# A change to a kernel

A Trainium2 kernel in raw Bass. Each change is traced through the code before it is run; then its result is given, and at the end why.

## The inputs

From the reference program:

~~~python
D_MODEL = 1024
BATCH = 1
SEQ = 256
DEPTH = 2
HGRN_HEADS = 8
HGRN_EXPAND = 128
HGRN_VDIM = 128
HGRN_KEY_WIDTH = HGRN_HEADS * HGRN_EXPAND
HGRN_VAL_WIDTH = HGRN_HEADS * HGRN_VDIM
HGRN_SCALE = HGRN_EXPAND ** -0.5
CHUNK = 64
F_MIN = 1e-6
CONV_CH = D_MODEL
CONV_K = 3
D_FF = 2816
N_EXPERTS = 8
TOP_K = 2
EPS = 1e-6
N_DENSE = (DEPTH + 1) // 2
N_MOE = DEPTH // 2
IN_SPLITS = (HGRN_KEY_WIDTH, HGRN_KEY_WIDTH, HGRN_VAL_WIDTH, HGRN_VAL_WIDTH,
             CONV_CH, CONV_CH, CONV_CH, D_MODEL, D_MODEL)
IN_WIDTH = sum(IN_SPLITS)
N_BRANCH = 4
BRANCH_W = 256
GM_GROUPS = 4
GM_CHUNK = 128
GM_GD = BRANCH_W // GM_GROUPS
POOL_WINDOWS = (2, 4, 8, 16)
POOL_GD = BRANCH_W // len(POOL_WINDOWS)
ATT_HEADS = 4
ATT_HD = BRANCH_W // ATT_HEADS
IDX_HEADS = 4
IDX_HD = 32
TOPK_MAX = 256
Q_BLOCK = 128
REL_BUCKETS = 32
REL_MAX_DIST = 128
CONV_K_2 = 31
IN_COLS = 2 * BRANCH_W + 4 * BRANCH_W + IDX_HEADS * IDX_HD + IDX_HD + IDX_HEADS + 2 * BRANCH_W + N_BRANCH * D_MODEL
def setup_inputs(seed=0):
    out = dict(first_inputs(seed))
    for name, value in second_inputs(seed + 1).items():
        if name != "x":
            out[name + "_2"] = value
    return out
def setup_inputs(seed=0):
    import zlib
    import numpy as np
    out = dict(_drawn_inputs(seed))
    spreads = {}
    factors = {'lower_bounds': 2.685, 'gm_v_g_2': 3.052, 'conv_ln_b_2': 4.691, 'conv_b_2': 3.182}
    for name, (base, spread) in spreads.items():
        noise = np.random.default_rng([zlib.crc32(name.encode()), seed]).standard_normal(out[name].shape)
        drawn = base * np.exp(spread * noise) if base else spread * noise
        out[name] = __import__('jax').numpy.asarray(drawn.astype(out[name].dtype))
    for name, factor in factors.items():
        out[name] = (out[name] * factor).astype(out[name].dtype)
    return out
~~~

## The kernel

This version passes the check below. Parts that the changes do not touch are left out, as marked.

~~~python
from contextlib import ExitStack, contextmanager
import numpy as np
import concourse.bass as bass
from concourse import mybir
F32 = mybir.dt.float32
F32R = mybir.dt.float32r
U8 = mybir.dt.uint8
I32 = mybir.dt.int32
ALU = mybir.AluOpType
ACT = mybir.ActivationFunctionType
AX = mybir.AxisListType.X
P = 128
S = 256
# ... lines 14 to 25 left out
BW = 256
REST = 164
TOPK = 64
REL_BUCKETS = 32
# ... lines 30 to 47 left out
GATHERED = {0: (0,), 1: (1, 2), 3: (3, 4), 5: (5, 6), 7: (7,)}
# ... lines 49 to 53 left out
class Tiles:
# ... lines 55 to 63 left out
    def up(self, name, event=None, n=1):
        s = self.prefix + name
        self.count[s] = self.count.get(s, 0) + n
        if event:
            self.events[event] = (s, self.count[s])
        return self.sem(s), n
    def at(self, event):
        s, v = self.known.get(event, (None, 1)) if self.known is not None else ("first_pass", 1)
        assert s, event
        return self.sem(s), v
# ... lines 74 to 93 left out
    def memory(self):
# ... lines 95 to 105 left out
        ], [
# ... lines 107 to 112 left out
            ("XEH", [P, KT, 2, P], F32R), ("XEL", [P, KT, 2, P], F32R),
# ... lines 114 to 121 left out
        self.SG_, self.GN_, self.XEH, self.XEL, self.PM, self.PT, self.YH = (z[n] for n in ("SG_", "GN_", "XEH", "XEL", "PM", "PT", "YH"))
# ... lines 123 to 138 left out
        ], [
            ("RB", [P, NT, 4, S], F32),
# ... lines 141 to 147 left out
        ], [
            ("pad2", [P, 4834], F32), ("bias_tmp", [P, 1028], F32),
        ])
        self.mcum, self.masks, self.E1, self.KQ, self.LFH, self.LFL, self.SM = (b[n] for n in ("mcum", "masks", "E1", "KQ", "LFH", "LFL", "SM"))
        self.SC, self.mload, self.RB, self.MP, self.WS, self.PW, self.pc2 = (b[n] for n in ("SC", "mload", "RB", "MP", "WS", "PW", "pc2"))
        self.gvb, self.ones, self.ones1, self.mask_load, self.GP, self.bias_tmp = (b[n] for n in ("gvb", "ones", "ones1", "mask_load", "GP", "bias_tmp"))
# ... lines 154 to 158 left out
        self.ps = self.stack.enter_context(self.nc.psum_tensor("ps", [P, 8, CW], F32))
# ... lines 160 to 175 left out
        at = (SQ if n % 2 == 0 else SF) * SEG
        return self.Z[:, at:at + 2 * CW].rearrange("p (i c) -> p i c", i=2)
    def head(self, s, h):
        at = s * SEG + (h // 4) * (NT * CW) + (h % 4) * P
# ... lines 180 to 186 left out
        at = S - P * t
        return self.skew[h, at:at + P * (2 * S - 1)].rearrange("(p l) -> p l", p=P)[:, 0:S]
class Engine:
    def __init__(self, eng, k):
        self.eng, self.k = eng, k
        self.n, self.shift, self.limit = 0, 0, N_SLABS
        self.early, self.owed, self.finish = 0, 0, None
    def branch_rows(self, k):
        Z = k.Z2[:].rearrange("p (n t c) -> p n t c", t=NT, c=CW)
# ... lines 196 to 203 left out
        eng, name = self.eng, type(self).__name__
        eng.br_cmp(self.more, 0, on_true=name + "_after", on_false=name + "_second", comp_op="IS_EQ").branch_hint(self.hint)
# ... lines 206 to 230 left out
class Sync(Engine):
# ... lines 232 to 241 left out
    def program(self):
# ... lines 243 to 249 left out
        sp.wait_ge(*k.at("e.flag"))
# ... lines 251 to 265 left out
class Scalar(Engine):
# ... lines 267 to 302 left out
    def norm_in(self, tag, gain):
# ... lines 304 to 310 left out
        if tag == "e.n":
            act.activation(k.XN[:, 0, :], k.X[:, 0, :], ACT.Square, accum_out=k.ss[:, 0:1]).then_inc(*k.up("act_step"))
            act.wait_ge(*k.now("act_step"))
            act.activation(k.rsin[:, 0:1], k.ss[:, 0:1], ACT.Sqrt, scale=1.0 / D, bias=k.eps).then_inc(*k.up("act_step", "e.n.rms0"))
# ... lines 315 to 320 left out
        for t in range(1 if tag == "e.n" else 0, NT):
            if tag == "g10n":
                act.wait_ge(*k.at(f"fin.out{t}1"))
            act.activation(k.XN[:, t, :], k.X[:, t, :], ACT.Square, accum_out=k.ss[:, t:t + 1]).then_inc(*k.up("act_step"))
        act.wait_ge(*k.now("act_step"))
        part = slice(1 if tag == "e.n" else 0, NT)
        act.activation(k.rsin[:, part], k.ss[:, part], ACT.Sqrt, scale=1.0 / D, bias=k.eps).then_inc(*k.up("act_step", f"{tag}.rms"))
    def exp_bounds(self, T):
        act, k = self.eng, self.k
        act.wait_ge(*k.at(T + "lbe"))
        act.activation(k.lb_e, k.lb_e, ACT.Exp).then_inc(*k.up("act_step", T + "lbx"))
# ... lines 332 to 334 left out
    def first_group(self, l, n):
        act, k = self.eng, self.k
        T, (s, g) = f"m{l}.", first_groups(l)[n]
# ... lines 338 to 341 left out
        if s == SF:
            if g == 0:
                act.mul(k.nrs, k.rsin, -1.0).then_inc(*k.up("act_step"))
            for t in range(NT):
                act.activation(to[:, t], src[:, t], ACT.Sigmoid, scale=k.rsin[:, t:t + 1])
            if g == 0:
                act.wait_ge(*k.now("act_step"))
# ... lines 349 to 358 left out
        bank = 2 * (n % 2)
# ... lines 360 to 396 left out
    def head_out(self, T, it):
        act, k = self.eng, self.k
        for b in range(2):
            h = 2 * it + b
            act.wait_ge(*k.at(f"{T}av{b}.{it}"))
            act.activation(k.head(SV, h), k.ps[:, 6 + b, 0:2 * P].rearrange("p (t c) -> p t c", t=NT), ACT.Copy).then_inc(*k.up("act_step"))
            for t in range(NT):
                col = 8 * (h // 4) + 4 * t + h % 4
                act.wait_ge(*k.now("act_step"))
                act.activation(k.SC[:, b], k.ps[:, 6 + b, t * P:(t + 1) * P], ACT.Square, accum_out=k.oss[:, col:col + 1]).then_inc(*k.up("act_step", f"{T}o{b}.{it}"))
# ... lines 407 to 416 left out
    def mixer1(self, l):
        act, k = self.eng, self.k
        T = f"m{l}."
# ... lines 420 to 424 left out
        act.activation(k.seg(SF), k.seg(SF), ACT.Ln).then_inc(*k.up("act_step", T + "logf"))
# ... lines 426 to 450 left out
        act.activation(k.orn, k.oss, ACT.Sqrt, scale=1.0 / P, bias=k.eps).then_inc(*k.up("act_step", T + "orms"))
        act.wait_ge(*k.at(T + "ev1.2"))
        act.activation(k.seg(SGO), k.seg(SGO), ACT.Silu).then_inc(*k.up("act_step", T + "g"))
        self.hi()
        act.wait_ge(*k.at(T + "ev2.3"))
        act.activation(k.seg(SGB), k.seg(SGB), ACT.Sigmoid).then_inc(*k.up("act_step", T + "gb"))
        self.hi()
        gw = k.pcols[:, l * LCOLS + 16:l * LCOLS + 17]
        self.turned(T + "o", lambda i: gw, bank0=4)
        self.hi()
        act.wait_ge(*k.at(T + "ev0.3"))
        act.activation(k.seg(SGA), k.seg(SGA), ACT.Sigmoid).then_inc(*k.up("act_step", T + "ga"))
        self.hi(2)
        self.turned(T + "ya", None, KT // 2, 0, 4, k.CVH)
        self.hi(2)
        self.turned(T + "yb", None, KT // 2, KT // 2, 6, k.CVH)
        self.hi(3)
        if l:
            self.root_table()
        self.hi()
    def gate(self, T, g, tiles, norm):
        act, k = self.eng, self.k
        r = g % 3
        act.wait_ge(*k.at(f"{T}.mm{g}"))
        if norm:
            src = k.ps[:, 2 * r:2 * r + NT, :]
            if g == 0:
                act.wait_ge(*k.at(f"{norm}.rs"))
            act.activation(k.SG[:, r, 0], src[:, 0, 0:S], ACT.Silu, scale=k.rsin[:, 0:1])
            act.activation(k.SG[:, r, 1], src[:, 1, 0:S], ACT.Silu, scale=k.rsin[:, 1:2]).then_inc(*k.up("act_gate", f"{T}.sg{g}"))
        else:
            act.activation(k.SG_[:, r:r + 1], k.ps[:, r:r + 1, 0:S], ACT.Silu).then_inc(*k.up("act_gate", f"{T}.sg{g}"))
    def turn(self, T, g, tiles):
        act, k = self.eng, self.k
        act.wait_ge(*k.at(f"{T}.tp{g}"))
        GH, src = (k.GH, k.ps[:, 6:8, 0:S]) if tiles == NT else (k.GH_, k.ps[:, 3, 0:S].rearrange("p (a b) -> p a b", a=2))
        act.activation(GH[:, 2 * g:2 * g + 2, :], src, ACT.Copy).then_inc(*k.up("act_split", f"{T}.gh{g}"))
    def up(self, T, tiles, norm=None, after_first=None):
        for g in range(FF_GROUPS):
            self.hi_pair()
            if g:
                self.turn(T, g - 1, tiles)
            self.gate(T, g, tiles, norm)
            if g < NT and after_first:
                after_first(g)
    def down(self, T, tiles, between=None):
        for j in range(FT // 2):
            if j == FT // 2 - 1 and self.finish:
                self.finish(0)
            self.hi()
            if j == 0:
                self.turn(T, FF_GROUPS - 1, tiles)
            if between:
                between(j)
    def ffn1(self):
        k = self.k
        self.norm_in("f0n", lambda i: k.pcols[:, 8 + i:9 + i])
        self.up("f0", NT, "f0n")
        self.exp_bounds("m1.")
        self.down("f0", NT)
    def gathered(self, T, e, c):
        act, k = self.eng, self.k
        if len(GATHERED[e]) == 2:
            if c % 2:
                b = c // 2
                act.wait_ge(*k.at(f"{T}.ga{e}.{c}"))
                act.activation(k.XEH[:, 2 * b:2 * b + 2], k.ps[:, 6 + b % 2, :].rearrange("p (a i b) -> p a i b", a=2, i=2),
                               ACT.Copy).then_inc(*k.up("act_split", f"{T}.xh{e}.{b}"))
        elif c % 4 == 3:
            b = c // 4
            act.wait_ge(*k.at(f"{T}.ga{e}.{c}"))
            act.activation(k.XEH[:, 4 * b:4 * b + 4, 0], k.ps[:, 6 + b, :].rearrange("p (a b) -> p a b", a=4), ACT.Copy).then_inc(*k.up("act_split", f"{T}.xh{e}.{b}"))
    def rows_high(self):
        act, k = self.eng, self.k
        act.wait_ge(*k.at("e.xn"))
        act.activation(k.XNH, k.XN[:], ACT.Copy).then_inc(*k.up("act_split", "e.xnh"))
    def place(self, T, e, j):
        act, k = self.eng, self.k
        U = f"{T}.e{e}"
        if j == 1:
            if e:
                act.wait_ge(*k.at(f"{T}.sc{e - 1}.1"))
                act.wait_ge(*k.at(f"{T}.e{e - 1}.yl"))
            act.wait_ge(*k.at(f"{U}.ptp"))
            act.activation(k.PT[:], k.ps[:, 3, 0:S], ACT.Copy)
# ... lines 536 to 548 stand in the diff
            self.gathered(T, 0, c)
        for e in range(NE):
# ... lines 551 to 557 stand in the diff
            self.down(U, 1, lambda j: self.place(T, e, j))
            act.wait_ge(*k.at(f"{U}.down"))
            if e < NE - 1:
                act.activation(k.YH[:], flat(k.ps[:, 4:6, :]), ACT.Copy, scale=k.gslot).then_inc(*k.up("act_split", f"{U}.yh"))
                continue
            for h in range(2):
                part = slice(h * CW, (h + 1) * CW)
                act.activation(k.YH[:, part], k.ps[:, 4 + h, :], ACT.Copy, scale=k.gslot).then_inc(*k.up("act_split", f"{U}.yh{h}"))
    def moe(self):
        act, k = self.eng, self.k
        self.norm_in("e.n", lambda i: k.pcols[:, LCOLS + 8 + i:LCOLS + 9 + i])
# ... lines 569 to 574 stand in the diff
        with self.overflow():
            act.wait_ge(*k.at("x.end_pe"))
            act.wait_ge(*k.at("x.end_dve"))
            with self.again():
                self.hi(LEAD)
                self.experts("x2")
            act.wait_ge(*k.at("x2.end_pe"))
            act.wait_ge(*k.at("x2.end_dve"))
        self.root_table()
    def final_roots(self):
        act, k = self.eng, self.k
        for t in range(NT):
            act.wait_ge(*k.at("x.end_dve" if t else "x.end_dve0"))
            act.activation(k.XN[:, t, :], k.X[:, t, :], ACT.Square, accum_out=k.ss[:, t:t + 1]).then_inc(*k.up("act_step"))
            act.wait_ge(*k.now("act_step"))
            act.activation(k.rs[:, t:t + 1], k.ss[:, t:t + 1], ACT.Sqrt, scale=1.0 / D, bias=k.eps).then_inc(*k.up("act_step", f"fin.rms{t}"))
    def post(self, T, t, ready, src, junk, root=1.0):
        act, k = self.eng, self.k
        if t == 0:
            self.root_table()
        act.wait_ge(*k.at(f"{ready}{t}"))
        act.activation(junk, src(t), ACT.Square, accum_out=k.ss[:, t:t + 1]).then_inc(*k.up("act_step", f"{T}.ss{t}"))
        act.wait_ge(*k.now("act_step"))
        bias = k.eps if root == 1.0 else k.eps4
        act.activation(k.rs[:, t:t + 1], k.ss[:, t:t + 1], ACT.Sqrt, scale=root * root / D, bias=bias).then_inc(*k.up("act_step", f"{T}.rms{t}"))
    def ff2(self, T, col):
        k = self.k
        gains = k.fin_gain if T == "g10" else k.pc2[:, col:col + KT]
        self.norm_in(T + "n", lambda i: gains[:, i:i + 1])
        self.up(T, NT, T + "n")
        junk = k.SG[:, 0:2].rearrange("p r t c -> p (r t c)")
        self.finish = lambda t: self.post(T + "p", t, T + ".down", lambda t: flat(k.ps[:, 4 * t:4 * t + 2, :]), junk, 2.0)
        self.down(T, NT)
    def wide_group(self, T, n):
        act, k = self.eng, self.k
        g, src = ORDER2[n], k.ps[:, 2 * (n % 2):2 * (n % 2) + NT, :]
        Z = k.Z2[:].rearrange("p (n t c) -> p n t c", t=NT, c=CW)
        act.wait_ge(*k.at(f"{T}w{n}.mm"))
        for t in range(NT):
            r = k.rsin[:, t:t + 1]
            if g == 3:
                act.activation(Z[:, g, t, 0:BW], src[:, t, 0:BW], ACT.Copy, scale=r)
                e = act.activation(Z[:, g, t, BW:], src[:, t, BW:], ACT.Sigmoid, scale=r)
            else:
                e = act.activation(Z[:, g, t], src[:, t], ACT.Gelu_apprx_tanh if g == 0 else ACT.Copy if g < 4 else ACT.Sigmoid, scale=r)
        e.then_inc(*k.up("act_evac", f"{T}z{g}"))
    def attend_exp(self, T, t):
        act, k = self.eng, self.k
        act.wait_ge(*k.at(f"{T}lm{t}"))
        for h in range(4):
            row = k.LG[:, h, 0:(t + 1) * P]
            e = act.activation(row, row, ACT.Exp, bias=k.small[:, 100 + h:101 + h], accum_out=k.small[:, 104 + h:105 + h])
        e.then_inc(*k.up("act_step", f"{T}ex{t}"))
    def attend_probs(self, T, t):
        act, k = self.eng, self.k
        act.wait_ge(*k.at(f"{T}sr{t}"))
        for h in range(4):
            row = k.LG[:, h, 0:(t + 1) * P]
            e = act.activation(row, row, ACT.Copy, scale=k.small[:, 104 + h:105 + h])
        e.then_inc(*k.up("act_step", f"{T}p{t}"))
    def attend_turned(self, T, t):
        act, k = self.eng, self.k
        act.wait_ge(*k.at(f"{T}pT{t}"))
        for s in range(t + 1):
            e = act.activation(probs(k)[:, s, :, t * P:(t + 1) * P], k.ps[:, 4 + s, :].rearrange("p (h q) -> p h q", h=4), ACT.Copy)
        e.then_inc(*k.up("act_evac", f"{T}pt{t}"))
    def mixer2(self, l):
        act, k = self.eng, self.k
        T = f"x{l}m."
        ps, pc, sm, rs = k.ps, k.pc2, k.small, k.rsin
        HP, CA, CB, QT, KTT, QI = k.HP, k.CA, k.CB, k.QT, k.KTT, k.QI
        Z = k.Z2[:].rearrange("p (n t c) -> p n t c", t=NT, c=CW)
        V = Z[:, 0, :, BW:]
        REL = flat(k.XN[:]).rearrange("p (h c) -> p h c", h=4)
        steps = iter(range(24))
        def main():
            n = next(steps)
            self.hi()
            if n % 2:
                self.wide_group(T, n // 2)
# ... lines 655 to 683 left out
        for t in range(NT):
            act.activation(CB[:, 1, :], V[:, t, :], ACT.Square, accum_out=ss[:, t:t + 1]).then_inc(*k.up("act_step"))
            act.wait_ge(*k.now("act_step"))
        act.activation(vr, ss, ACT.Sqrt, scale=1.0 / BW, bias=k.eps).then_inc(*k.up("act_step", T + "vr"))
# ... lines 688 to 724 left out
        act.activation(CB[:, 0, :], ps[:, 7, 0:S], ACT.Sqrt, scale=1.0 / BW, bias=k.eps).then_inc(*k.up("act_step", T + "sd"))
# ... lines 726 to 729 left out
        for c in range(2):
            act.activation(CA[:, c, :], CA[:, c, :], ACT.Silu, scale=pc[:, 88 + c:89 + c], bias=pc[:, 90 + c:91 + c]).then_inc(*k.up("act_step", T + "conv"))
# ... lines 732 to 762 left out
class Vector(Engine):
# ... lines 764 to 771 left out
        slot, at = self.slot(), self.place_of()
# ... lines 773 to 791 left out
    def rest_tile(self, tag, t, gain, pairs=range(KT // 2)):
        dve, k = self.eng, self.k
        banks = ENTRY[tag][1 + t]
        for p in pairs:
# ... lines 796 to 855 left out
        both = s.rearrange("p (o c) -> p o c", o=1).broadcast_to([P, 2, KT])
# ... lines 857 to 933 left out
        at = slice(4 * g, 4 * g + 4)
# ... lines 935 to 938 left out
        T = f"m{l}."
        c0, ps, pc = l * LCOLS, k.ps, k.pcols
# ... lines 941 to 1024 left out
    def up(self, T, tiles, norm=None, after_first=None):
        for g in range(FF_GROUPS):
            self.lo(2)
            if g:
                self.turn(T, g - 1, tiles)
            self.gate(T, g, tiles, norm)
            if g < NT and after_first:
                after_first(g)
    def down(self, T, tiles, between=None):
# ... lines 1034 to 1060 left out
    def gathered(self, T, e, c):
        dve, k = self.eng, self.k
        if len(GATHERED[e]) == 2:
            if c % 2:
                b = c // 2
                dve.wait_ge(*k.at(f"{T}.xh{e}.{b}"))
                dve.tensor_tensor(k.XEL[:, 2 * b:2 * b + 2], k.ps[:, 6 + b % 2, :].rearrange("p (a i b) -> p a i b", a=2, i=2),
                                  k.XEH[:, 2 * b:2 * b + 2], ALU.subtract).then_inc(*k.up("dve_split", f"{T}.xl{e}.{b}"))
        elif c % 4 == 3:
            b = c // 4
            dve.wait_ge(*k.at(f"{T}.xh{e}.{b}"))
            dve.tensor_tensor(k.XEL[:, 4 * b:4 * b + 4, 0], k.ps[:, 6 + b, :].rearrange("p (a b) -> p a b", a=4), k.XEH[:, 4 * b:4 * b + 4, 0],
                              ALU.subtract).then_inc(*k.up("dve_split", f"{T}.xl{e}.{b}"))
    def scatter(self, T, e, t):
        dve, k = self.eng, self.k
        dve.wait_ge(*k.at(f"{T}.sc{e}.{t}"))
        dve.tensor_tensor(k.X[:, t, :], flat(k.ps[:, 4 + 2 * t:6 + 2 * t, :]), k.X[:, t, :], ALU.add).then_inc(*k.up("dve_x", f"{T}.add{e}.{t}"))
# ... lines 1078 to 1089 left out
    def experts(self, T, POS, gates=None):
# ... lines 1091 to 1097 left out
        for e in range(NE):
            U = f"{T}.e{e}"
            if U == f"x.e{NE - 2}":
                self.hint = dve.mark_branch_hint_location()
            self.up(U, 1, None, (lambda t: self.scatter(T, e - 1, t)) if e else None)
            if U == f"x.e{NE - 1}":
                dve.wait_ge(*k.at("e.flag"))
                self.more = dve.value_load(k.mo[0:1, 230:231].bitcast(I32), min_val=0, max_val=1)
            self.down(U, 1, lambda j: self.place(T, e, j, POS))
            if e < NE - 1:
                dve.wait_ge(*k.at(f"{U}.yh"))
                dve.scalar_tensor_tensor(out=k.YL[:], in0=flat(k.ps[:, 4:6, :]), scalar=k.gslot, in1=k.YH[:], op0=ALU.mult, op1=ALU.subtract).then_inc(*k.up("dve_split", f"{U}.yl"))
                continue
            for h in range(2):
                part = slice(h * CW, (h + 1) * CW)
                dve.wait_ge(*k.at(f"{U}.yh{h}"))
                dve.scalar_tensor_tensor(out=k.YL[:, part], in0=k.ps[:, 4 + h, :], scalar=k.gslot, in1=k.YH[:, part], op0=ALU.mult,
                                         op1=ALU.subtract).then_inc(*k.up("dve_split", f"{U}.yl{h}"))
        for t in range(NT):
            self.scatter(T, NE - 1, t)
# ... lines 1118 to 1122 left out
    def first_max(self, src, m, onehot):
        dve, k = self.eng, self.k
        A, TM, RI = k.hot(1), k.mo[:, 292:294], k.small[:, 144:152]
# ... lines 1126 to 1140 left out
    def bias_rows(self):
        dve, k = self.eng, self.k
        rbt = k.bias_tmp[0:REL_BUCKETS, 0:4]
        rbb = k.bias_tmp[0:REL_BUCKETS, 4 + 2 * S:4 + 4 * S].rearrange("p (h l) -> p h l", h=4)
        dve.wait_ge(*k.at("rbt"))
        dve.tensor_copy(rbb, rbt.rearrange("p (h o) -> p h o", o=1).broadcast_to([REL_BUCKETS, 4, P])).then_inc(*k.up("dve_step", "rbb"))
    def moe(self):
        dve, k = self.eng, self.k
        ps, mo, rs = k.ps, k.mo, k.rsin
# ... lines 1150 to 1187 left out
        def gates():
# ... lines 1189 to 1198 left out
            self.step(ts(FLAG, CNT[:, 0:1], float(P), None, ALU.is_gt), "e.flag")
# ... lines 1200 to 1236 left out
    def attend_logits(self, T, t, l):
# ... lines 1238 to 1245 left out
        for r in range(2):
            dve.scalar_tensor_tensor(out=LG[:, r:4:2, :], in0=k.ps[:, 6 + r, :].rearrange("p (b c) -> p b c", b=2)[:, :, 0:keys], scalar=0.125,
                                     in1=k.RB[:, t, r:4:2, 0:keys], op0=ALU.mult, op1=ALU.add).then_inc(*k.up("dve_step", f"{T}lg{t}"))
# ... lines 1249 to 1285 left out
    def gated(self, T, n, t, ready, into, event):
        dve, k = self.eng, self.k
        bank, gate = 2 * (n % 2) + 4 * t, 4 + 2 * n
        Z = k.Z2[:].rearrange("p (n t c) -> p n t c", t=NT, c=CW)
# ... lines 1290 to 1298 left out
    def mixer2(self, l):
        dve, k = self.eng, self.k
        T = f"x{l}m."
        ps, pc, sm = k.ps, k.pc2, k.small
        HP, CA, CB, SCO = k.HP, k.CA, k.CB, k.SCO
        Z = k.Z2[:].rearrange("p (n t c) -> p n t c", t=NT, c=CW)
        U, V, A, GT = Z[:, 0, :, 0:BW], Z[:, 0, :, BW:], Z[:, 3, :, 0:BW], Z[:, 3, :, BW:]
# ... lines 1306 to 1359 left out
        dve.tensor_tensor(U, U, V, ALU.mult).then_inc(*k.up("dve_gate", T + "g"))
# ... lines 1361 to 1383 left out
        for n, src in enumerate((k.WRK[:], k.KTT[:], k.QT[:], CA[:])):
            dve.wait_ge(*k.at(f"{T}xh{n}"))
            dve.tensor_tensor(k.XL[:, 2 * n:2 * n + 2, :], src, k.XH[:, 2 * n:2 * n + 2, :], ALU.subtract).then_inc(*k.up("dve_split", f"{T}xl{n}"))
# ... lines 1387 to 1436 left out
class Tensor(Engine):
    def slab(self, terms, event=None):
        pe, k = self.eng, self.k
        slot, at = self.slot(), self.place_of()
        pe.wait_ge(k.of("act_hi"), 2 * self.n + 2)
        for ps, xh, xl, cols, first, last in terms:
            pe.matmul(ps, xh, k.whi[:, slot, cols], start=first, stop=False)
            pe.matmul(ps, xl, k.whi[:, slot, cols], start=False, stop=False)
        pe.wait_ge(k.of("dve_lo"), 2 * self.n + 2)
        for ps, xh, xl, cols, first, last in terms:
# ... lines 1447 to 1449 left out
    def pair(self, first, second, events, split=None, between=None, early=None):
# ... lines 1451 to 1456 left out
        for t in range(NT):
            for s, terms in enumerate((first, second)):
                half = len(terms) // 2
                for i in range(0, half, 2):
# ... lines 1461 to 1468 left out
                    for ps, xh, xl, cols, first_of, last_of in two:
                        pe.matmul(ps, xh, k.whi[:, slots[s], cols], start=first_of, stop=False)
                        pe.matmul(ps, xl, k.whi[:, slots[s], cols], start=False, stop=False)
# ... lines 1472 to 1475 left out
                    for ps, xh, xl, cols, first_of, last_of in two:
# ... lines 1477 to 1483 left out
    def columns(self, half, bank, XH, XL, tiles=NT, step=1):
# ... lines 1485 to 1509 left out
    def busy(self, n):
        pe, k = self.eng, self.k
        for _ in range(n):
            pe.matmul(k.ps[:, 1, :], k.XH[:, 0, 0:P], flat(k.XH[:, 0:2, :]), start=True, stop=True)
# ... lines 1514 to 1531 left out
    def project(self, event, bank, step=1, split=None, XH=None, XL=None, between=None):
# ... lines 1533 to 1552 left out
        g, bank = n // 2, 2 * ((3 * it + j) % 2)
# ... lines 1554 to 1615 left out
        T = f"m{l}."
# ... lines 1617 to 1651 left out
        pe.wait_ge(*k.at(T + "ev1.3"))
        self.project(T + "b.mm0", 0, split=T + "cv", XH=k.CVH, XL=k.CVL)
        pe.wait_ge(*k.at(T + "ev2.3"))
        self.project(T + "b.mm1", 2, XH=k.CVH, XL=k.CVL, split=T + "cv", between=lambda: self.turned(
            T + "o", [T + "on0"], lambda i, t: O[:, i // 4, t, (i % 4) * P:(i % 4 + 1) * P], bank0=4, ready2=[T + "on1"]))
        pe.wait_ge(*k.at(T + "b.ev0"))
        self.project(T + "a.mm0", 0, split=T + "o")
        pe.wait_ge(*k.at(T + "b.ev1"))
        self.project(T + "a.mm1", 2, split=T + "o", between=lambda: self.turned(T + "ya", [T + "merged0"], y(0), KT // 2, 4))
        pe.wait_ge(*k.at(T + "ya1.l"))
        self.slab(self.columns(0, 0, k.CVH, k.CVL))
        self.turned(T + "yb", [T + "merged1"], y(1), KT // 2, 6)
        self.slab(self.columns(0, 2, k.CVH, k.CVL))
        pe.wait_ge(*k.at(T + "yb1.l"))
        self.leave("e.n" if l else "f0n", self.columns(1, 0, k.CVH, k.CVL), self.columns(1, 2, k.CVH, k.CVL), (T + "w2.mm0", None, T + "w2.mm1"))
    def turn(self, T, g, tiles):
        pe, k = self.eng, self.k
        r = g % 3
        GN, turned = (k.GN[:, r], k.ps[:, 6:8, 0:S]) if tiles == NT else (k.GN_[:, r:r + 1], k.ps[:, 3, 0:S].rearrange("p (a b) -> p a b", a=2))
        pe.wait_ge(*k.at(f"{T}.gn{g}"))
        if g:
            pe.wait_ge(*k.at(f"{T}.gl{g - 1}"))
        for fb in range(2):
            for t in range(tiles):
                mm = pe.transpose(turned[:, fb, t * P:(t + 1) * P], GN[:, t, fb * P:(fb + 1) * P], k.ident[:])
        mm.then_inc(*k.up("pe_turn", f"{T}.tp{g}"))
    def up(self, T, tiles, norm=None, after_first=None, second=None, XH=None, XL=None):
        pe, k = self.eng, self.k
        if tiles == NT:
            XH, XL = k.XH, k.XL
        for g in range(FF_GROUPS):
            if g >= 3:
                pe.wait_ge(*k.at(f"{T}.gn{g - 3}"))
            if norm and g == 0:
                self.enter(norm, self.columns(0, 0, XH, XL), self.columns(1, 0, XH, XL), (None, f"{T}.mm0"))
            for half in range(2 if g or not norm else 0):
                if second and g == 0 and half:
                    pe.wait_ge(*k.at(second))
                self.slab(self.columns(half, tiles * (g % 3), XH, XL, tiles), f"{T}.mm{g}" if half else None)
            if g:
                self.turn(T, g - 1, tiles)
            if g < NT and after_first:
                after_first(g)
    def down(self, T, tiles, between=None, then=None):
        pe, k = self.eng, self.k
        GH, GL, banks = (k.GH, k.GL, ((0, 1), (4, 5))) if tiles == NT else (k.GH_, k.GL_, ((4, 5),))
        n = FT // 2
        for j in range(n):
            if j == 0:
                pe.wait_ge(*k.at(f"{T}.gn{FF_GROUPS - 2}"))
                pe.wait_ge(*k.at(f"{T}.gl0"))
            elif j == FF_GROUPS - 2 or j == FF_GROUPS - 1:
                pe.wait_ge(*k.at(f"{T}.gl{j}"))
                if tiles == NT and j == FF_GROUPS - 2:
                    pe.wait_ge(*k.at(f"{T}.gl{j + 1}"))
                    self.leave(then, self.rows(j, n, GH, GL, banks), self.rows(j + 1, n, GH, GL, banks), (f"{T}.down0", None, f"{T}.down1"))
                if tiles == NT:
                    continue
            self.slab(self.rows(j, n, GH, GL, banks), f"{T}.down" if j == n - 1 else None)
            if j == 0:
                self.turn(T, FF_GROUPS - 1, tiles)
            if between:
                between(j)
    def ffn1(self):
        self.up("f0", NT, "f0n")
        self.down("f0", NT, then="m1.n")
    def gather(self, T, e, c):
        pe, k = self.eng, self.k
        pe.wait_ge(*k.at(f"{T}.pm{e}"))
        part = slice(c * P, (c + 1) * P)
        if len(GATHERED[e]) == 2:
            if c >= 4 and c % 2 == 0:
                pe.wait_ge(*k.at(f"{T}.xl{e}.{c // 2 - 2}"))
            o = k.ps[:, 6 + c // 2 % 2, (c % 2) * S:(c % 2 + 1) * S]
            for t in range(NT):
                pe.matmul(o, k.XNH[:, t, part], flat(k.PM[:, t]), start=t == 0, stop=False)
                if T == "x" and e == 1 and c == 0 and t == NT - 1:
                    pe.wait_ge(*k.at("e.xnl"))
                mm = pe.matmul(o, k.XNL[:, t, part], flat(k.PM[:, t]), start=False, stop=t == NT - 1)
        else:
# ... lines 1732 to 1747 stand in the diff
        for h in range(2):
            if e == NE - 1:
                pe.wait_ge(*k.at(f"{T}.e{e}.yl{h}"))
            elif h == 0:
                pe.wait_ge(*k.at(f"{T}.e{e}.yl"))
            o = k.ps[:, 4 + 2 * t + h, :]
            pe.matmul(o, k.PT[:, t * P:(t + 1) * P], k.YH[:, h * CW:(h + 1) * CW], start=True, stop=False)
            mm = pe.matmul(o, k.PT[:, t * P:(t + 1) * P], k.YL[:, h * CW:(h + 1) * CW], start=False, stop=True)
        mm.then_inc(*k.up("pe_prod", f"{T}.sc{e}.{t}"))
    def place(self, T, e, j, GATE):
        pe, k = self.eng, self.k
        U = f"{T}.e{e}"
        if j == 1:
            pe.wait_ge(*k.at(f"{U}.gl{FF_GROUPS - 1}"))
            i = int(e - 1 in GATHERED and len(GATHERED[e - 1]) == 2)
            for t in range(NT):
                pe.transpose(k.ps[:, 3, t * P:(t + 1) * P], k.PM[:, t, i, :].bitcast(F32), k.ident[:])
            for t in range(NT):
                mm = pe.matmul(k.ps[:, 3, S:S + 1], k.PM[:, t, i, :].bitcast(F32), GATE[:, t, e:e + 1], start=t == 0, stop=t == NT - 1)
            mm.then_inc(*k.up("pe_prod", f"{U}.ptp"))
        elif 1 < j < 2 + KT and e + 1 in GATHERED:
            self.gather(T, e + 1, j - 2)
    def experts(self, T, GATE):
        pe, k = self.eng, self.k
        for c in range(KT):
            self.gather(T, 0, c)
        for e in range(NE):
            U = f"{T}.e{e}"
            if U == f"x.e{NE - 2}":
                self.hint = pe.mark_branch_hint_location()
            i = int(e not in GATHERED)
            pairs = 4 if len(GATHERED[e - i]) == 2 else 2
            if not i:
# ... lines 1781 to 1790 stand in the diff
            self.down(U, 1, lambda j: self.place(T, e, j, GATE))
        for t in range(NT):
            self.scatter(T, NE - 1, t)
        k.events[f"{T}.end_pe"] = k.events[f"{T}.sc{NE - 1}.1"]
    def moe(self):
        pe, k = self.eng, self.k
        ps, mo = k.ps, k.mo
        self.norm_tile("e.n", 1)
        pe.wait_ge(*k.at("e.rws"))
        for c in range(KT):
            if c % 2 == 0:
                pe.wait_ge(*k.at(f"e.n.l0{c // 2}"))
                pe.wait_ge(*k.at(f"e.n.l1{c // 2}"))
# ... lines 1804 to 1817 stand in the diff
        pe.matmul(o[:, NE:2 * NE], k.ltri[:, 1, :], SEL[:, 0, :], start=False, stop=True, skip_group_check=True).then_inc(*k.up("pe_prod", "e.cum"))
# ... lines 1819 to 1825 stand in the diff
        with self.overflow():
            pe.wait_ge(*k.at("x.end_dve"))
            with self.again():
                self.experts("x2", GATE)
            pe.wait_ge(*k.at("x2.end_pe"))
            pe.wait_ge(*k.at("x2.end_dve"))
    def ff2(self, T, then):
        self.up(T, NT, T + "n")
        self.down(T, NT, then=then)
    def attend_logits(self, T, t):
        pe, k = self.eng, self.k
        pe.wait_ge(*k.at(T + "tc" if t == 0 else T + "lg0"))
        for h in range(4):
            r = slice(64 * (h % 2), 64 * (h % 2 + 1))
            keys = (t + 1) * P
            mm = pe.matmul(k.ps[:, 6 + h % 2, (h // 2) * S:(h // 2) * S + keys], k.QT[r, h // 2, t * P:(t + 1) * P], k.KTT[r, h // 2, 0:keys], start=True, stop=True)
        mm.then_inc(*k.up("pe_prod", f"{T}qk{t}"))
    def attend_turn(self, T, t):
        pe, k = self.eng, self.k
        pe.wait_ge(*k.at(f"{T}p{t}"))
        if t:
            pe.wait_ge(*k.at(f"{T}pt0"))
            pe.wait_ge(*k.at(f"{T}dt1"))
        for s in range(t + 1):
            for h in range(4):
                mm = pe.transpose(k.ps[:, 4 + s, h * P:(h + 1) * P], k.LG[:, h, s * P:(s + 1) * P], k.ident[:])
        mm.then_inc(*k.up("pe_turn", f"{T}pT{t}"))
    def channel_sum(self, event, src):
        pe, k = self.eng, self.k
        for c in range(2):
            mm = pe.matmul(k.ps[:, 7, 0:S], k.ones[:], src[:, c, :], start=c == 0, stop=c == 1)
        mm.then_inc(*k.up("pe_prod", event))
    def pool_windows(self, T, half):
        pe, k = self.eng, self.k
        PP = k.Z2[:].rearrange("p (n t c) -> p n t c", t=NT, c=CW)[:, 1, :, 0:BW]
        for i in range(2):
            g, o = 2 * half + i, k.ps[0:64, 5, i * S:(i + 1) * S]
            pe.matmul(o, PP[:, 0, g * 64:(g + 1) * 64], k.MP[:, g, 0:S], start=True, stop=False, skip_group_check=True)
            mm = pe.matmul(o[:, P:], PP[:, 1, g * 64:(g + 1) * 64], k.MP[:, g, S:], start=False, stop=True, skip_group_check=True)
        mm.then_inc(*k.up("pe_prod", f"{T}d{half}"))
    def pool_project(self, T, half):
        pe, k = self.eng, self.k
        for i in range(2):
            mm = pe.matmul(k.ps[i * 64:(i + 1) * 64, 7, half * S:(half + 1) * S], k.PW[0:64, 2 * half + i, :], k.QI[0:64, i, :], start=True, stop=True)
        mm.then_inc(*k.up("pe_prod", f"{T}pj{half}"))
    def mixer2(self, l):
        pe, k = self.eng, self.k
        T = f"x{l}m."
        ps = k.ps
        Z = k.Z2[:].rearrange("p (n t c) -> p n t c", t=NT, c=CW)
        U, V = Z[:, 0, :, 0:BW], Z[:, 0, :, BW:]
        Q, K, VA, A = Z[:, 1, :, BW:], Z[:, 2, :, 0:BW], Z[:, 2, :, BW:], Z[:, 3, :, 0:BW]
        QN, KN4 = (k.LG[:, i, :].rearrange("p (t c) -> p t c", t=NT) for i in range(2))
        steps = iter(range(24))
        def main():
            n, half = divmod(next(steps), 2)
            if half == 0 and n >= 2:
                pe.wait_ge(*k.at(f"{T}z{ORDER2[n - 2]}"))
            self.slab(self.columns(half, 2 * (n % 2), k.XH, k.XL), f"{T}w{n}.mm" if half else f"{T}w{n}.h0" if n == 11 else None)
        idx = [(ps[:, 2, t * S:(t + 1) * S], k.XH[:, c, t * P:(t + 1) * P], k.XL[:, c, t * P:(t + 1) * P], slice(c * S, (c + 1) * S), c == 0, c == KT - 1)
               for t in range(NT) for c in range(KT)]
        next(steps)
        self.enter(T + "n", idx, self.columns(0, 0, k.XH, k.XL), (T + "idx", None))
        pe.wait_ge(*k.at(T + "idxn"))
        for i, src in enumerate((QN, KN4)):
            for t in range(NT):
                mm = pe.transpose(ps[:, 4, i * S + t * P:i * S + (t + 1) * P], src[:, t, :], k.ident[:])
        mm.then_inc(*k.up("pe_turn", T + "ti"))
        main()
        pe.wait_ge(*k.at(T + "qi"))
        for t in range(NT):
            for h in range(4):
                r = slice(32 * h, 32 * (h + 1))
                keys = (t + 1) * P
                mm = pe.matmul(ps[:, 4 + h, keys:2 * keys], k.QI[r, 0, t * P:(t + 1) * P], k.QI[r, 1, 0:keys], start=True, stop=True)
        mm.then_inc(*k.up("pe_prod", T + "ip"))
        main()
        main()
        pe.wait_ge(*k.at(T + "h"))
        pe.wait_ge(*k.at(T + "rel"))
# ... lines 1906 to 1933 left out
        for c in range(2):
            for t in range(NT):
                mm = pe.transpose(ps[:, 5, c * S + t * P:c * S + (t + 1) * P], U[:, t, c * P:(c + 1) * P], k.ident[:])
# ... lines 1937 to 2008 left out
class Pool(Engine):
# ... lines 2010 to 2033 left out
    def loads2(self):
        pool, k = self.eng, self.k
        pool.wait_ge(*k.at(f"m1.o1.{HEADS // 2 - 1}"))
        pool.dma_start(k.bias_tmp[0:REL_BUCKETS, 0:4], k.a["rel_bias_2"]).then_inc(*k.up("d_rbt", "rbt", 16))
        pool.dma_start(k.bias_tmp[0:REL_BUCKETS, 4:4 + 2 * S], k.a["bucket_of"]).then_inc(*k.up("d_hot", "hot", 16))
# ... lines 2039 to 2042 left out
    def moe(self):
# ... lines 2044 to 2046 left out
        dist = k.RB[:].rearrange("p t h l -> p (t h l)").rearrange("p (h l) -> p h l", h=4)
        pool.wait_ge(*k.at("distc"))
# ... lines 2049 to 2052 left out
        for t in range(NT):
            for h in range(4):
                pool.wait_ge(*k.at(f"x.e{3 + 2 * t + h // 2}.mm{2 + 5 * (h % 2)}"))
                pool.dma_start(k.RB[:, t, h, :], k.skewed(h, t)).then_inc(*k.up("d_rb", "rb", 16))
# ... lines 2057 to 2072 left out
        T = f"x{l}m."
# ... lines 2074 to 2130 left out
    same, before, after = s // BLOCK == t // BLOCK, s > t, s <= t
# ... lines 2132 to 2142 left out
def bucket_table():
    n = np.maximum(S - np.arange(2 * S), 0)
    half = REL_BUCKETS // 2
    large = half + (np.log(np.maximum(n, 1).astype(np.float32) / np.float32(half)) / np.float32(np.log(128 / half)) * np.float32(REL_BUCKETS - half)).astype(np.int32)
    b = np.where(n < half, n, np.minimum(large, REL_BUCKETS - 1))
    return (b[None, :] == np.arange(REL_BUCKETS)[:, None]).astype(np.float32)
# ... lines 2149 to 2213 left out
~~~

## The check

Each version is built for the chip and then run in the instruction-level simulator with its race detector on. The run must end, and the outputs must be finite and agree with the reference within bounds. A version can fail by a data race, a semaphore race, a deadlock, NaN or inf, wrong values, a read of memory that it has not written, or a refusal by the build. The simulator fills memory that was never written with NaN and refuses most reads of bytes that still belong to an earlier tile. The race detector takes semaphore waits and drains, with what follows from them, as order. Queue order serves between TensorE's matmuls and transposes, except in the row-tile case below; on another engine it does not order a compute instruction's write after an earlier compute instruction's read, whatever the distance. It also counts as data races, when nothing orders them, two engines on one PSUM bank and 32-partition quadrant, reads included; two matmuls from different row tiles of one tiling mode into one bank and quadrant; and two Pool instructions in which different Q7 cores both read or both write the same 16 partitions, the cores being counted from each operand's start partition. A wait on an engine's compute instruction covers its earlier compute instructions. Most reads of SBUF or PSUM bytes last written under another tensor's name are refused, padding included.

## Change 1, to the kernel above

~~~diff
--- before.py
+++ after.py
@@ -536,13 +536,10 @@
             act.activation(k.gslot, k.ps[:, 3, S:S + 1], ACT.Copy).then_inc(*k.up("act_step", f"{U}.pt"))
         elif 1 < j < 2 + KT and e + 1 in GATHERED:
             self.gathered(T, e + 1, j - 2)
-    def distances(self, g):
-        act, k = self.eng, self.k
-        if g:
-            self.rows_high()
-            return
+    def distances(self):
+        act, k = self.eng, self.k
         act.wait_ge(*k.at("dist"))
-        act.activation(k.RB[:].rearrange("p t h l -> p (t h l)").rearrange("p (h l) -> p h l", h=4), k.ps[:, 4:8, :], ACT.Copy).then_inc(*k.up("act_step", "distc"))
+        act.activation(k.RB[:].rearrange("p t h l -> p (t h l)").rearrange("p (h l) -> p h l", h=4), k.ps[:, 0:4, :], ACT.Copy).then_inc(*k.up("act_step", "distc"))
     def experts(self, T):
         act, k = self.eng, self.k
         for c in range(KT):
@@ -551,7 +548,7 @@
             U = f"{T}.e{e}"
             if U == f"x.e{NE - 2}":
                 self.hint = act.mark_branch_hint_location()
-            self.up(U, 1, None, self.distances if U == "x.e0" else None)
+            self.up(U, 1, None, (lambda g: g and self.rows_high()) if U == "x.e0" else None)
             if U == f"x.e{NE - 1}":
                 act.wait_ge(*k.at("e.flag"))
                 self.more = act.value_load(k.mo[0:1, 230:231].bitcast(I32), min_val=0, max_val=1)
@@ -569,6 +566,7 @@
         self.hi()
         self.early = 1
         W2 = k.mo[:, 296:298]
+        self.distances()
         act.wait_ge(*k.at("e.w2"))
         act.activation(W2, W2, ACT.Exp).then_inc(*k.up("act_step", "e.w2e"))
         self.experts("x")
@@ -1732,16 +1730,13 @@
             for t in range(NT):
                 mm = pe.matmul(k.ps[:, 6 + c // 4, (c % 4) * P:(c % 4 + 1) * P], k.XN[:, t, part], k.PM[:, t, 0, :].bitcast(F32), start=t == 0, stop=t == NT - 1)
         mm.then_inc(*k.up("pe_prod", f"{T}.ga{e}.{c}"))
-    def distances(self, g):
-        pe, k = self.eng, self.k
-        if g:
-            return
+    def distances(self, heads):
+        pe, k = self.eng, self.k
         rbb = k.bias_tmp[0:REL_BUCKETS, 4 + 2 * S:4 + 4 * S].rearrange("p (h l) -> p h l", h=4)
         pe.wait_ge(*k.at("rbb"))
         pe.wait_ge(*k.at("hot"))
-        pe.wait_ge(*k.at("e.flag"))
-        for h in range(4):
-            mm = pe.matmul(k.ps[:, 4 + h, :], rbb[:, h, :], k.bias_tmp[0:REL_BUCKETS, 4:4 + 2 * S], start=True, stop=True)
+        for h in heads:
+            mm = pe.matmul(k.ps[:, h, :], rbb[:, h, :], k.bias_tmp[0:REL_BUCKETS, 4:4 + 2 * S], start=True, stop=True)
         mm.then_inc(*k.up("pe_prod", "dist"))
     def scatter(self, T, e, t):
         pe, k = self.eng, self.k
@@ -1781,10 +1776,10 @@
                 pe.wait_ge(*k.at(f"{T}.xl{e}.{pairs // 2 - 1}"))
             if e:
                 pe.wait_ge(*k.at(f"{T}.e{e - 1}.pt"))
-            self.up(U, 1, None, (lambda t: self.scatter(T, e - 1, t)) if e else self.distances if U == "x.e0" else None,
-                    None if i else f"{T}.xl{e}.{pairs - 1}", k.XEH[:, :, i, :], k.XEL[:, :, i, :])
             if U == "x.e0":
                 pe.wait_ge(*k.at("distc"))
+            self.up(U, 1, None, (lambda t: self.scatter(T, e - 1, t)) if e else None,
+                    None if i else f"{T}.xl{e}.{pairs - 1}", k.XEH[:, :, i, :], k.XEL[:, :, i, :])
             if e:
                 pe.wait_ge(*k.at(f"{T}.add{e - 1}.0"))
                 pe.wait_ge(*k.at(f"{T}.add{e - 1}.1"))
@@ -1804,14 +1799,14 @@
             pe.matmul(ps[0:2 * NE, 6, 0:S], k.RWS[:, c, :], k.XH[:, c, :], start=c == 0, stop=False)
             mm = pe.matmul(ps[0:2 * NE, 6, 0:S], k.RWS[:, c, :], k.XL[:, c, :], start=False, stop=c == KT - 1)
         mm.then_inc(*k.up("pe_prod", "e.lt"))
-        self.busy(2)
+        self.distances((0,))
         pe.wait_ge(*k.at("e.ltc"))
         for t in range(NT):
             mm = pe.transpose(ps[:, 7, t * 2 * NE:(t + 1) * 2 * NE], k.LT[0:2 * NE, t * P:(t + 1) * P], k.ident[0:2 * NE, 0:2 * NE])
         mm.then_inc(*k.up("pe_turn", "e.lg"))
         SEL, GATE = k.hot(5), mo[:, 180:196].rearrange("p (t e) -> p t e", e=NE)
         o = ps[:, 5, :]
-        self.busy(9)
+        self.distances((1, 2, 3))
         pe.wait_ge(*k.at("e.sel"))
         pe.wait_ge(*k.at("e.ltri"))
         pe.matmul(o[:, 0:2 * NE], k.ltri[:, 0, :], flat(SEL), start=True, stop=True)
@@ -1819,7 +1814,6 @@
         o = ps[:, 4, :]
         pe.matmul(o[:, 2 * NE:3 * NE], k.ltri[:, 1, :], SEL[:, 0, :], start=True, stop=False)
         pe.matmul(o[:, 2 * NE:3 * NE], k.ltri[:, 1, :], SEL[:, 1, :], start=False, stop=True).then_inc(*k.up("pe_prod", "e.count"))
-        self.busy(3)
         self.experts("x", GATE)
         pe.wait_ge(*k.at("e.flag"))
         self.more = pe.value_load(mo[0:1, 230:231].bitcast(I32), min_val=0, max_val=1)
~~~

### Trace

1. The hunks in order.
 - Scalar `distances` loses its `g` argument and copies PSUM banks 0:4 instead of 4:8 into `RB`, event `distc`.
 - Scalar `experts` passes a lambda that runs `rows_high` only for g = 1 of x.e0.
 - Scalar `moe` calls `distances()` before the `e.w2` wait.
 - Tensor `distances(heads)` writes bank h, drops the wait on `e.flag`, and increments `pe_prod` under `dist` once per call.
 - Tensor `experts` moves the `distc` wait ahead of x.e0's `up`.
 - Tensor `moe` replaces `busy(2)` and `busy(9)` by heads (0,) and (1, 2, 3), and removes `busy(3)`.

2. Does the two-fold use of `dist` give Scalar the right count? `up` stores `self.events[event] = (s, self.count[s])`, so the second call overwrites the first. `at` reads `known`, which holds the final entry once the first pass is over. Scalar therefore waits for the increment on head 3's matmul. `mm` is bound in both calls, since neither tuple is empty. Matmuls complete in program order as the Trainium skill's TensorE page states, so heads 0, 1 and 2 have landed too. `pe_prod` is raised by one engine only, in order, so no other increment can meet the wait early.

3. Who still uses banks 0 to 3 when head 0 is written? Mixer1 ends with `self.leave("e.n" ..., self.columns(1, 0, ...), self.columns(1, 2, ...))`, whose products sit in the low banks and feed the residual X.
 Head 0 comes after the `e.lt` loop, which waits for `e.n.l0{c // 2}` and `e.n.l1{c // 2}` at c = 0, 2, 4, 6, hence pairs 0 to 3 of both tiles. Those low parts come from transposes of X, so X's tile 1 was complete and the banks feeding it had been read.
 If the entry transposes use low banks (the `ENTRY` table is left out), their readers are the splits: the last low parts follow the high parts by data. A wait on an engine's compute instruction covers that engine's earlier compute instructions. The old `busy(2)` already wrote bank 1 here; banks 0, 2 and 3 close by the same `e.n.l1` waits.

4. Does any routing result live in banks 0 to 3 after that? The Tensor lines shown put `e.lt` in bank 6, `e.lg` in bank 7, the cumulative sums in bank 5 and the count in bank 4. Heads 0 to 3 take banks 0 to 3. Scalar reads 0:4 while Tensor may be writing 4, 5, 6 and 7: different banks, no collision. The gather for expert 0 has one entry in `GATHERED[0]`, so it writes `6 + c // 4`, banks 6 and 7. The removed `busy(3)` would have written bank 1 during Scalar's read; it is gone.

5. When is bank 0 next written? `up` for x.e0 uses `tiles * (g % 3)` with tiles = 1: g = 0 bank 0, g = 1 bank 1, g = 2 bank 2, g = 3 bank 0. `turn` writes bank 3 from g = 1. All follow `pe.wait_ge(*k.at("distc"))`, now ahead of `self.up`. For e = 7 and in x2 the condition is false, and the data are long consumed. This place is covered.

6. What did the dropped `e.flag` wait guard? It kept the old matmuls off banks 4 to 7 until Vector had read the count and sums. The next writer of banks 4 and 5 is now `down` of x.e0, which first waits for `x.e0.gn9` (FF_GROUPS is 11: 2816 over 256).
 Could Vector still owe the count read then? `gates` holds the `e.flag` step and goes to Vector's `experts`; the printed loop over e never calls it, so its call lies in the left-out lines ahead of the loop. Vector's gn and gl are therefore issued later, and the wait covers the count read. Banks 6 and 7 are rewritten by the gather only behind `x.pm0`, which needs the routing result. `GATE` is read in `place` at j = 1, behind `gl10`. All closed by Vector waits that remain.

7. Can Scalar's early wait close a cycle? Scalar's order is `norm_in`, `hi()`, `distances()`, `e.w2`, `experts`. Tensor reaches heads 1 to 3 after `e.ltc` and `e.lg`; neither is raised by Scalar, whose moe lines are all visible. Tensor's waits between `e.lt` and `dist` are `rbb`, `hot` and `e.ltc`. Tensor then needs `distc`, which Scalar gives right after `dist` with nothing else before it. No cycle there.

8. Can `rbb` or `hot` close one? `hot` is a Pool DMA behind `m1.o1.3`, an event of mixer1, and raised in `loads2`. `rbb` comes from Vector's `bias_rows`, which waits only for `rbt`, issued at the same place. The danger: if Vector calls `bias_rows` after waiting for `e.lg`, Tensor now holds `e.lg` behind `rbb`, and both stop. The call is in left-out lines. `bias_rows` is a method of its own standing before `moe`, and no printed line of `moe` or `experts` calls it. Nothing printed shows the bad order, so the point stays open and supports no finding.

9. Is `RB` free earlier? It is overlaid in a list of regions that may share bytes with mixer1 buffers; the layout is partly left out. Scalar's write follows `dist`, so Tensor's instructions up to head 3 and Vector's up to `e.ltc` are complete, which includes mixer1's product path. Tensor reads `ltri` after `dist`, but its place is not printed. Pool touches `RB` only after `wait_ge(*k.at("distc"))`, and the reloads wait for x.e3 and later. The reader of the old contents that could remain is not shown.

10. `rows_high`: for g = 0 the lambda gives 0, for g = 1 it runs as before. At that point `gate` has waited for `x.e0.mm1`, which Tensor issued after expert 0's gather of `XN`; ordering that used to come from `dist` survives.

11. Operands: each matmul has K = 32 partitions starting at 0, fp32, 512 columns, one bank, `start=True`, the same operands as before. All use row tile 0, so no two differing row tiles meet in a bank. The Scalar copy keeps its shapes, [128, 4, 512] on both sides, and head h stays at index h, so values keep their places.

12. Weighing: no printed access is left unordered. The riskiest new access is Tensor's write of banks 0 to 3 between mixer1's products and expert 0's groups; the `e.n.l1` waits close it before, and the moved `distc` wait closes it after. The remaining risks are the unseen position of `bias_rows` (deadlock) and `RB`'s overlay (data race). The forecast is that the version passes.

Verdict before the run: it passes the check (chance of passing: 78 in 100).

### Result

The version passed the check.

## Why change 1 passed

A near version failed with a data race:

~~~text
PsumBankConflict: PSUM bank conflict (core 0): PE WRITE(ps) and the earlier Activation READ(ps) both use PSUM bank 1, partitions 0-31, and nothing orders them: the earlier instruction is Activation instruction #684 and engine PE is only synchronized with Activation instructions through #681.
Prior Instruction I-4116 : ACT Activation wait:S[pe_prod]>=70 out=[dt.float32@RB_set:[[2048, 128], [1, 2048]]] in=[dt.float32@ps_set:[[4096, 128], [1, 2048]], 0, 1, 0] func=ActivationFunctionType.Copy  update:S[act_step]++1
[cut]
~~~

From that version to this one:

~~~diff
--- before.py
+++ after.py
@@ -1815,5 +1815,4 @@
         pe.matmul(o[:, 2 * NE:3 * NE], k.ltri[:, 1, :], SEL[:, 0, :], start=True, stop=False)
         pe.matmul(o[:, 2 * NE:3 * NE], k.ltri[:, 1, :], SEL[:, 1, :], start=False, stop=True).then_inc(*k.up("pe_prod", "e.count"))
-        self.busy(3)
         self.experts("x", GATE)
         pe.wait_ge(*k.at("e.flag"))
~~~

The tightest point is Scalar's one copy out of `k.ps[:, 0:4, :]`, which now runs while Tensor goes on with routing. Until `distc`, Tensor may touch none of banks 0 to 3. After head 3 the printed Tensor lines write only bank 5 (the cumulative sums), bank 4 (the count) and banks 6 and 7 (expert 0's gather, `6 + c // 4`). The next low-bank write is x.e0's `up` at g = 0, bank 0, and `pe.wait_ge(*k.at("distc"))` now stands before it.

The near version differs by one line, `self.busy(3)`, before `self.experts("x", GATE)`. `busy` writes `k.ps[:, 1, :]`, and there it precedes the `distc` wait. Its message names a PE write of bank 1 against I-4116, the ACT Copy into `RB` of 2048 columns, which is four banks. PE was synchronized with Activation only through #681, while the copy is #684. The PE instruction's id is cut, so that it is one of `busy`'s matmuls is likely rather than named; the one-line difference supports it.

The deciding rule is in the check's text and the message: two engines on one PSUM bank and quadrant need an order, reads included. The Trainium skill's PSUM page gives the same hazard for the chip. Deleting the three matmuls removes the unordered write; the `distc` wait orders the rest.

The trace in hindsight. Step 4 decided it, with step 5: it names `busy(3)` as a bank 1 write during Scalar's read and notes that it is gone, which is the near version's fault. This version does not have that fault. 

Some closings rested on left-out lines. Step 6 placed the call of `gates` ahead of Vector's loop by inference. Step 8 could not see where `bias_rows` is called, and step 9 could not see `RB`'s overlay or the lines of Pool's `moe` before its `distc` wait. The pass settles for the simulated run that `rbb` closes no deadlock and that no race on `RB` was reported. Chip behaviour is not run.

To carry over. When a PSUM read is moved earlier into a stretch that holds filler matmuls, list every bank that TensorE writes between the producing matmul and the wait on the reader's event, fillers such as `busy` included.
